# A change to a kernel

A Trainium2 kernel in Tile. Each change is traced through the code before it is run; then its result is given, and at the end why.

## The reference

~~~python
import math
import jax, jax.numpy as jnp
from jax import lax
import numpy as np
D_MODEL = 1024
BATCH = 1
SEQ = 512
DEPTH = 1
D_RNN = D_MODEL // 2
N_RNN_BLOCKS = 8
RNN_BLOCK = D_RNN // N_RNN_BLOCKS
CONV_WIDTH = 4
CONV_LEFT = 2
LRU_C = 8.0
N_ATTN_HEADS = 8
HEAD_DIM = 64
D_ATTN = N_ATTN_HEADS * HEAD_DIM
DILATED_PATTERNS = ((128, 1), (512, 4), (2048, 16))
Q_BLOCK = 128
N_BUCKETS = 32
MAX_DISTANCE = 1024
D_MIX = D_RNN + D_ATTN
D_IN = 2 * D_RNN + 3 * D_ATTN
D_FF = 4 * D_MODEL
EPS = 1e-6
NEG_INF = -1e30
kernel_name = "hybrid_rglru_dilated_attn_block"
def rms_norm(x, g):
    xf = x.astype(jnp.float32)
    y = xf * lax.rsqrt(jnp.mean(xf * xf, axis=-1, keepdims=True) + EPS)
    return (y * g.astype(jnp.float32)).astype(x.dtype)
def t5_bucket(rel):
    nb = N_BUCKETS // 2
    max_exact = nb // 2
    ret = jnp.where(rel > 0, nb, 0)
    n = jnp.abs(rel)
    nf = jnp.maximum(n, 1).astype(jnp.float32)
    large = max_exact + (jnp.log(nf / max_exact) / math.log(MAX_DISTANCE / max_exact)
                         * (nb - max_exact)).astype(jnp.int32)
    large = jnp.minimum(large, nb - 1)
    return ret + jnp.where(n < max_exact, n, large)
def centred_depthwise_conv(x, w, b):
    S = x.shape[1]
    xp = jnp.pad(x, ((0, 0), (CONV_LEFT, CONV_WIDTH - 1 - CONV_LEFT), (0, 0)))
    y = b
    for k in range(CONV_WIDTH):
        y = y + xp[:, k:k + S] * w[k]
    return y
def rg_lru(x, wa, ba, wx, bx, lam, reverse):
    B, S, _ = x.shape
    xb = x.reshape(B, S, N_RNN_BLOCKS, RNN_BLOCK)
    r = jax.nn.sigmoid((jnp.einsum('bsnc,ncd->bsnd', xb, wa).reshape(B, S, D_RNN) + ba).astype(jnp.float32))
    i = jax.nn.sigmoid((jnp.einsum('bsnc,ncd->bsnd', xb, wx).reshape(B, S, D_RNN) + bx).astype(jnp.float32))
    log_a = -LRU_C * jax.nn.softplus(-lam.astype(jnp.float32)) * r
    a = jnp.exp(log_a)
    b_in = jnp.sqrt(-jnp.expm1(2.0 * log_a)) * (i * x.astype(jnp.float32))
    def combine(c1, c2):
        a1, b1 = c1
        a2, b2 = c2
        return a1 * a2, a2 * b1 + b2
    _, h = lax.associative_scan(combine, (a, b_in), reverse=reverse, axis=1)
    return h
def dilated_attention(q, k, v, rel_bias):
    B, S, H, Dh = q.shape
    nb = S // Q_BLOCK
    scale = Dh ** -0.5
    pats = []
    for window, dil in DILATED_PATTERNS:
        half = window // (2 * dil)
        offs = jnp.arange(-half, half + 1, dtype=jnp.int32) * dil
        bias = rel_bias[t5_bucket(offs)].astype(jnp.float32).T
        pats.append((offs, bias))
    q_blocks = q.reshape(B, nb, Q_BLOCK, H, Dh).transpose(1, 0, 2, 3, 4)
    def one_block(args):
        qb, n = args
        pos = n * Q_BLOCK + jnp.arange(Q_BLOCK, dtype=jnp.int32)
        outs, lses = [], []
        for offs, bias in pats:
            kpos = pos[:, None] + offs[None, :]
            valid = (kpos >= 0) & (kpos < S)
            kidx = jnp.clip(kpos, 0, S - 1)
            kg = k[:, kidx]
            vg = v[:, kidx]
            logits = jnp.einsum('bqhd,bqjhd->bhqj', qb, kg).astype(jnp.float32) * scale
            logits = logits + bias[None, :, None, :]
            logits = jnp.where(valid[None, None], logits, NEG_INF)
            lse = jax.nn.logsumexp(logits, axis=-1)
            p = jnp.exp(logits - lse[..., None])
            outs.append(jnp.einsum('bhqj,bqjhd->bqhd', p.astype(v.dtype), vg).astype(jnp.float32))
            lses.append(lse)
        w = jax.nn.softmax(jnp.stack(lses, axis=0), axis=0)
        w = jnp.transpose(w, (0, 1, 3, 2))[..., None]
        o = jnp.sum(w * jnp.stack(outs, axis=0), axis=0)
        return o.astype(q.dtype)
    out = lax.map(one_block, (q_blocks, jnp.arange(nb, dtype=jnp.int32)))
    return out.transpose(1, 0, 2, 3, 4).reshape(B, S, H * Dh)
def setup_inputs(seed: int = 0) -> dict:
    key = jax.random.key(seed)
    ks = jax.random.split(key, 24)
    f32 = jnp.float32
    def nrm(k, shape, s):
        return jax.random.normal(k, shape, f32) * s
    def gain(k, shape):
        return 1.0 + 0.02 * jax.random.normal(k, shape, f32)
    def lam(k):
        u = jax.random.uniform(k, (DEPTH, D_RNN), f32, minval=0.9, maxval=0.999)
        s = u ** (1.0 / LRU_C)
        return jnp.log(s) - jnp.log1p(-s)
    return {
        "x": jax.random.normal(ks[0], (BATCH, SEQ, D_MODEL), f32),
        "attn_norm_g": gain(ks[1], (DEPTH, D_MODEL)),
        "w_in": nrm(ks[2], (DEPTH, D_MODEL, D_IN), D_MODEL ** -0.5),
        "conv_w": nrm(ks[3], (DEPTH, CONV_WIDTH, D_RNN), CONV_WIDTH ** -0.5),
        "conv_b": nrm(ks[4], (DEPTH, D_RNN), 0.01),
        "lru_wa_fwd": nrm(ks[5], (DEPTH, N_RNN_BLOCKS, RNN_BLOCK, RNN_BLOCK), RNN_BLOCK ** -0.5),
        "lru_ba_fwd": nrm(ks[6], (DEPTH, D_RNN), 0.01),
        "lru_wx_fwd": nrm(ks[7], (DEPTH, N_RNN_BLOCKS, RNN_BLOCK, RNN_BLOCK), RNN_BLOCK ** -0.5),
        "lru_bx_fwd": nrm(ks[8], (DEPTH, D_RNN), 0.01),
        "lru_lam_fwd": lam(ks[9]),
        "lru_wa_bwd": nrm(ks[10], (DEPTH, N_RNN_BLOCKS, RNN_BLOCK, RNN_BLOCK), RNN_BLOCK ** -0.5),
        "lru_ba_bwd": nrm(ks[11], (DEPTH, D_RNN), 0.01),
        "lru_wx_bwd": nrm(ks[12], (DEPTH, N_RNN_BLOCKS, RNN_BLOCK, RNN_BLOCK), RNN_BLOCK ** -0.5),
        "lru_bx_bwd": nrm(ks[13], (DEPTH, D_RNN), 0.01),
        "lru_lam_bwd": lam(ks[14]),
        "rel_bias": nrm(ks[15], (N_BUCKETS, N_ATTN_HEADS), 0.5),
        "norm_rnn_g": gain(ks[16], (DEPTH, D_RNN)),
        "norm_attn_g": gain(ks[17], (DEPTH, D_ATTN)),
        "w_out": nrm(ks[18], (DEPTH, D_MIX, D_MODEL), D_MIX ** -0.5),
        "mlp_norm_g": gain(ks[19], (DEPTH, D_MODEL)),
        "w_up": nrm(ks[20], (DEPTH, D_MODEL, D_FF), D_MODEL ** -0.5),
        "w_down": nrm(ks[21], (DEPTH, D_FF, D_MODEL), D_FF ** -0.5),
        "final_norm_g": gain(ks[22], (D_MODEL,)),
    }
def reference(x, attn_norm_g, w_in, conv_w, conv_b,
              lru_wa_fwd, lru_ba_fwd, lru_wx_fwd, lru_bx_fwd, lru_lam_fwd,
              lru_wa_bwd, lru_ba_bwd, lru_wx_bwd, lru_bx_bwd, lru_lam_bwd,
              rel_bias, norm_rnn_g, norm_attn_g, w_out,
              mlp_norm_g, w_up, w_down, final_norm_g):
    B, S, _ = x.shape
    for l in range(DEPTH):
        h = rms_norm(x, attn_norm_g[l])
        proj = h @ w_in[l]
        xr, gate, q, k, v = jnp.split(
            proj, [D_RNN, 2 * D_RNN, 2 * D_RNN + D_ATTN, 2 * D_RNN + 2 * D_ATTN], axis=-1)
        xr = centred_depthwise_conv(xr, conv_w[l], conv_b[l])
        h_f = rg_lru(xr, lru_wa_fwd[l], lru_ba_fwd[l], lru_wx_fwd[l], lru_bx_fwd[l], lru_lam_fwd[l], False)
        h_b = rg_lru(xr, lru_wa_bwd[l], lru_ba_bwd[l], lru_wx_bwd[l], lru_bx_bwd[l], lru_lam_bwd[l], True)
        y_rnn = (h_f + h_b).astype(x.dtype) * jax.nn.gelu(gate)
        qh = q.reshape(B, S, N_ATTN_HEADS, HEAD_DIM)
        kh = k.reshape(B, S, N_ATTN_HEADS, HEAD_DIM)
        vh = v.reshape(B, S, N_ATTN_HEADS, HEAD_DIM)
        y_attn = dilated_attention(qh, kh, vh, rel_bias)
        mix = jnp.concatenate([rms_norm(y_rnn, norm_rnn_g[l]), rms_norm(y_attn, norm_attn_g[l])], axis=-1)
        x = x + mix @ w_out[l]
        h = rms_norm(x, mlp_norm_g[l])
        x = x + jnp.square(jax.nn.relu(h @ w_up[l])) @ w_down[l]
    return rms_norm(x, final_norm_g)
_drawn_inputs = setup_inputs
def setup_inputs(seed=0):
    import zlib
    import numpy as np
    out = dict(_drawn_inputs(seed))
    spreads = {}
    factors = {'lru_ba_fwd': 41.056,
     'lru_bx_fwd': 31.713,
     'lru_ba_bwd': 41.651,
     'lru_bx_bwd': 30.773,
     'norm_rnn_g': 74.933,
     'norm_attn_g': 79.315,
     'mlp_norm_g': 14.172,
     'final_norm_g': 22.615}
    for name, (base, spread) in spreads.items():
        noise = np.random.default_rng([zlib.crc32(name.encode()), seed]).standard_normal(out[name].shape)
        drawn = base * np.exp(spread * noise) if base else spread * noise
        out[name] = __import__('jax').numpy.asarray(drawn.astype(out[name].dtype))
    for name, factor in factors.items():
        out[name] = (out[name] * factor).astype(out[name].dtype)
    return out
~~~

## The kernel

This version passes the check below. Parts that the changes do not touch are left out, as marked.

~~~python
import math
from collections import deque
from contextlib import ExitStack
import numpy as np
import concourse.bass as bass
import concourse.tile as tile
from concourse import mybir
from concourse._compat import with_exitstack
from concourse.masks import make_identity
FT = mybir.dt.float32
FR = mybir.dt.float32r
AF = mybir.ActivationFunctionType
OP = mybir.AluOpType
P = 128
S = 512
D = 1024
KD = D // P
NH = 8
DH = 64
NBUCK = 32
MAXD = 1024
PATTERNS = ((128, 1), (512, 4), (2048, 16))
EPS = 1e-6
LRU_C = 8.0
NEG = -1e30
DFF = 4096
NF = DFF // P
PRE = 4
GA = 4
SC = (24, 26, 28, 30, 32, 34, 40, 42, 48, 50, 56, 58)
HF = NF // 2
NQ = HF // 4
TH = S // 2
VEC = {}
_o = 0
for _n, _w in (("ag", 8), ("w0", 4), ("w1", 4), ("w2", 4), ("w3", 4), ("cb", 4),
               ("ba0", 4), ("bx0", 4), ("ba1", 4), ("bx1", 4), ("lam", 8),
# ... lines 38 to 40 left out
NVEC = _o
# ... lines 42 to 63 left out
def hybrid_kernel(ctx: ExitStack, tc, xw, xT, w_in, w_v, w_out, w_up, w_dn, gates, vecs, rel, onehot, fg, out):
    nc = tc.nc
    consts = ctx.enter_context(tc.tile_pool(name="consts", bufs=1))
    big = ctx.enter_context(tc.tile_pool(name="big", bufs=1))
    stream = ctx.enter_context(tc.tile_pool(name="stream", bufs=3))
    work = ctx.enter_context(tc.tile_pool(name="work", bufs=1))
    dram = ctx.enter_context(tc.tile_pool(name="dram", bufs=1, space=bass.MemoryType.DRAM))
    psum = ctx.enter_context(tc.tile_pool(name="psum", bufs=1, space=bass.MemoryType.PSUM))
    ctx.enter_context(tc.manual_schedule(engines={nc.tensor.engine, nc.scalar.engine, nc.vector.engine, nc.gpsimd.engine}))
    act = nc.scalar.activation
    stt = nc.vector.scalar_tensor_tensor
    NG = 48
    def g_(name, dt=FT, shape=(P, S)):
        return work.tile(list(shape), dt, name=name, tag="g", bufs=NG)
    def small(name, w):
        return work.tile([P, w], FT, name=name, tag="sm%d" % w, bufs=8)
    def ps_(name, tag):
        return psum.tile([P, S], FT, name=name, tag=tag, bufs={"pj": 4, "gs": 2, "et": 2}[tag])
    def f(t):
        return t.bitcast(FT)
    vt = consts.tile([P, NVEC], FT, name="vt")
    nc.scalar.dma_start(vt, vecs)
    def vec(n, i):
        return vt[:, VEC[n] + i:VEC[n] + i + 1]
    ones = consts.tile([P, P], FT, name="ones")
    nc.vector.memset(ones, 1.0)
    epsb = consts.tile([P, 1], FT, name="epsb")
    nc.vector.memset(epsb, EPS)
    ident = consts.tile([P, P], FT, name="ident")
    make_identity(nc, ident)
    mhalf = consts.tile([P, 4], FT, name="mhalf")
    nc.gpsimd.memset(mhalf, -0.5)
    warm = consts.tile([P, 1], FT, name="warm")
    act(warm, epsb, AF.Exp)
    pwarm = ps_("pwarm", "et")
    for _ in range(8):
        nc.tensor.matmul(pwarm[:, :P], lhsT=ones, rhs=ones, start=True, stop=True)
    def softplus_consts():
        ts, tt = nc.gpsimd.tensor_scalar, nc.gpsimd.tensor_tensor
        lam = vt[:, VEC["lam"]:VEC["lam"] + 8]
        e8, sp, z, z2, pl = [small(n, 8) for n in ("e8", "sp8", "z8", "z28", "pl8")]
        cneg = consts.tile([P, 8], FT, name="cneg")
        chalf = consts.tile([P, 8], FT, name="chalf")
        stt(e8, lam, -1.0, lam, op0=OP.mult, op1=OP.max)
        nc.vector.tensor_scalar(sp, lam, -1.0, 0.0, op0=OP.mult, op1=OP.max)
        yield
        act(e8, e8, AF.Exp, scale=-1.0)
# ... lines 111 to 122 left out
        ts(pl, pl, 2.0, None, op0=OP.mult)
        tt(sp, pl, sp, op=OP.add)
        ts(cneg, sp, -LRU_C, None, op0=OP.mult)
        ts(chalf, sp, 0.5 * LRU_C, None, op0=OP.mult)
        yield cneg, chalf
    spc = softplus_consts()
    next(spc)
    chunks = []
    chunks.extend([None] * 3)
    chunks.append(w_in[3])
    for kp in range(4):
        chunks.append(w_v[kp])
    for ct in range(4, 8):
        chunks.append(w_in[ct])
    for p in range(4):
        chunks.append(w_in[8 + p])
        chunks.append(w_in[12 + p])
    for h in range(2):
        for c in range(4):
            chunks.append(w_out[h, c])
    for h in range(2):
        for ff in range(HF):
            chunks.append(w_up[h * HF + ff])
        for a, b in (("11", "s1"), ("s2", "22"), ("s3", "21")):
            for q in range(NQ):
                chunks.extend([(h, a, q), (h, b, q)])
        chunks.extend([(h, "s4", q) for q in range(NQ)])
    C_V, C_G, C_QK, C_WO, C_UP = 4, 8, 12, 20, 28
    CH = HF + 7 * NQ
    raws, splits = {}, {}
    st = {"rc": 0}
    def wblock(h, b, q):
        return w_dn[h, int(b[1]) - 1, (int(b[0]) - 1) * NQ + q]
    plain = deque(i for i, c in enumerate(chunks) if c is not None and not (isinstance(c, tuple) and c[1][0] == "s"))
    def emit_dma():
        if plain:
            i = plain.popleft()
            r = stream.tile([P, 1024], FT, name="wraw", tag="wraw", bufs=3)
            nc.sync.dma_start(r, wblock(*chunks[i]) if isinstance(chunks[i], tuple) else chunks[i])
            raws[i] = r
    def conv_hi(i):
        if i < len(chunks):
            hi = stream.tile([P, 1024], FR, name="whi", tag="whi", bufs=4)
            act(hi, raws[i], AF.Copy)
            splits[i] = (hi,)
    def conv_lo(i):
        if i < len(chunks):
            r = raws.pop(i)
            lo = stream.tile([P, 1024], FR, name="wlo", tag="wlo", bufs=4)
            nc.vector.tensor_tensor(lo, r, f(splits[i][0]), op=OP.subtract)
            splits[i] += (lo,)
            c = chunks[i]
            if isinstance(c, tuple) and c[1][0] == "s":
                nxt = {"s1": ("s2", "22"), "s2": ("s4", "21")}.get(c[1])
                if nxt:
                    nc.gpsimd.dma_start(r, wblock(c[0], nxt[1], c[2]), accum_op=OP.add)
                    raws[C_UP + c[0] * CH + HF + {"s2": 2 * NQ + 2 * c[2], "s4": 6 * NQ + c[2]}[nxt[0]]] = r
            else:
                emit_dma()
    def feed(c, k):
        if k == 2:
            conv_hi(c + 3)
        elif k == 4:
            conv_lo(c + 3)
    def mm3(o, a, b, first, last):
        nc.tensor.matmul(o, lhsT=a[0], rhs=b[0], start=bool(first), stop=False)
        nc.tensor.matmul(o, lhsT=a[0], rhs=b[1], start=False, stop=False)
        nc.tensor.matmul(o, lhsT=a[1], rhs=b[0], start=False, stop=bool(last))
    gwr = {}
    def gate_load(t):
        gwr[t] = g_("gwr")
        nc.sync.dma_start(gwr[t], gates[t])
    h_hi = big.tile([P, KD, S], FR, name="h_hi", tag="bigA")
    h_lo = big.tile([P, KD, S], FR, name="h_lo", tag="bigB")
    XW = S + 3 * P
    xwt, w3 = [], []
    for k in range(KD):
        if 4 <= k < 7:
            xwt.append(stream.tile([P, 1024], FT, name="wraw", tag="wraw", bufs=3)[:, :XW])
        else:
            xwt.append(work.tile([P, 1024], FT, name="tw", tag="tw", bufs=4)[:, :XW])
        if k == 0:
            nc.sync.dma_start(xwt[0][:, :S], xw[0][:, :S])
            nc.sync.dma_start(xwt[0][:, S:], xw[0][:, S:])
        else:
            nc.sync.dma_start(xwt[k], xw[k])
    sqx = {}
    def cvx(k):
        x, w = xwt[k][:, :S], xwt[k][:, S:]
        act(h_hi[:, k, :], x, AF.Copy, scale=vec("ag", k))
        hi, lo = g_("w3h", FR), g_("w3l", FR)
        if k == 0:
            nc.vector.tensor_copy(hi[:, :3 * P], w)
        else:
            act(hi[:, :3 * P], w, AF.Copy)
        stt(h_lo[:, k, :], x, vec("ag", k), f(h_hi)[:, k, :], op0=OP.mult, op1=OP.subtract)
        nc.vector.tensor_tensor(lo[:, :3 * P], w, f(hi)[:, :3 * P], op=OP.subtract)
        w3.append((hi, lo))
    def sq(k):
        sqx[k] = g_("sqx")
        act(sqx[k], xwt[k][:, :S], AF.Square)
    def addsq(k):
        nc.vector.tensor_tensor(sqx[0], sqx[0], sqx.pop(k), op=OP.add)
    cvx(0)
    next(spc)
# ... lines 228 to 240 left out
    def hk(k):
        return (h_hi[:, k, :], h_lo[:, k, :])
    def wk(c, k):
        if c < 3:
            return tuple(t[:, c * P:(c + 1) * P] for t in w3[k])
        hi, lo = splits[c]
        return (hi[:, k * P:(k + 1) * P], lo[:, k * P:(k + 1) * P])
    def fan(t, c, n, w):
        base = t[:, c:c + 1]
        return bass.AP(tensor=base.tensor, offset=base.offset, ap=[base.ap[0]] + ([[1, n]] if n > 1 else []) + [[0, w]])
    def rows_of(cols, tag):
        pr = ps_("prow", tag)
        for tt in range(4):
            nc.tensor.transpose(pr[:, tt * P:(tt + 1) * P], cols(tt), ident)
        return pr
    def rstd_cols(ssc, n):
        v = small("rv", 4)
        nc.vector.tensor_scalar(v, ssc, 1.0 / n, EPS, op0=OP.mult, op1=OP.add)
        r = consts.tile([P, 4], FT, name="rcol_%d" % st["rc"])
        st["rc"] += 1
        nc.gpsimd.tensor_tensor(r, v, mhalf, op=OP.pow)
        return r
    def row_tile(cols, tag):
        pr = rows_of(lambda tt: fan(cols, tt, 1, P), tag)
        r = g_("rrow")
        act(r, pr, AF.Copy)
        return r
    def col_sums(ss, tag):
        pc = ps_("pcs", tag)
        for tt in range(4):
            nc.tensor.matmul(pc[:, tt:tt + 1], lhsT=ss[:, tt * P:(tt + 1) * P], rhs=ones[:, 0:1], start=True, stop=True)
        return pc[:, 0:4]
    pxr = {t: ps_("pxr", "pj") for t in range(3)}
    for k in range(KD):
        if k == KD - 1:
            rcol = rstd_cols(col_sums(sqx[0], "et"), D)
        if k == 0:
            for i, (a, b) in enumerate(((0, 0), (0, 1), (1, 0))):
                for t in range(3):
                    nc.tensor.matmul(pxr[t], lhsT=wk(t, 0)[a], rhs=hk(0)[b], start=i == 0, stop=False)
            continue
        for t in range(3):
            mm3(pxr[t], wk(t, k), hk(k), False, k == KD - 1)
    relt = consts.tile([NBUCK + 1, NH], FT, name="relt")
    nc.scalar.dma_start(relt, rel)
    oht = [work.tile([NBUCK + 1, S], FT, name="oht", tag="g", bufs=NG) for _ in range(2)]
    for i in range(2):
        nc.scalar.dma_start(oht[i], onehot[:, i * S:(i + 1) * S])
    nbd = dram.tile([NH, 2 * S], FT, name="nbd")
    def bias_prep():
        for i in range(2):
            pbz = ps_("pbias", "pj")
            nc.tensor.matmul(pbz[0:NH, :], lhsT=relt, rhs=oht[i], start=True, stop=True)
            nbs = g_("nbs", shape=(NH, S))
            nc.vector.tensor_scalar(nbs, pbz[0:NH, :], -1.0, None, op0=OP.mult)
            nc.scalar.dma_start(nbd[:, i * S:(i + 1) * S], nbs)
    tws = {}
    def load_tw(h):
        t = work.tile([P, 1024], FT, name="tw", tag="tw", bufs=4)[:, :896]
        ap = bass.AP(tensor=nbd.tensor, offset=nbd.offset + h * 2 * S, ap=[[1, P], [1, 896]])
        nc.sync.dma_start(t, ap)
        tws[h] = t
    xc, xch, xcl, gt = {}, {}, {}, {}
    gwt, gact = {}, {}
    def gate_weights(t):
        raw = gwr.pop(t)
        hi, lo = g_("gwh", FR), g_("gwl", FR)
        act(hi, raw, AF.Copy)
        nc.gpsimd.tensor_tensor(lo, raw, f(hi), op=OP.subtract)
        gwt[t] = (hi, lo)
    xrt = {}
    def conv_a(t, pp):
        xr = g_("xr")
        nc.vector.tensor_tensor(xr, pp, rstd, op=OP.mult)
        c = g_("xc")
        act(c, xr, AF.Identity, scale=vec("w2", t), bias=vec("cb", t))
        xrt[t], xc[t] = xr, c
    def conv_b(t):
        xr, c = xrt.pop(t), xc[t]
        stt(c[:, 2:], xr[:, :S - 2], vec("w0", t), c[:, 2:], op0=OP.mult, op1=OP.add)
        stt(c[:, 1:], xr[:, :S - 1], vec("w1", t), c[:, 1:], op0=OP.mult, op1=OP.add)
        stt(c[:, :S - 1], xr[:, 1:], vec("w3", t), c[:, :S - 1], op0=OP.mult, op1=OP.add)
    def conv_h(t):
        xch[t] = g_("xch", FR)
        act(xch[t], xc[t], AF.Copy)
    def conv_c(t):
        xcl[t] = g_("xcl", FR)
        nc.vector.tensor_tensor(xcl[t], xc[t], f(xch[t]), op=OP.subtract)
    def lru_gate(t, m):
        hi, lo = gwt[t]
        pg = ps_("pg", "pj")
        sl = slice(m * P, (m + 1) * P)
        mm3(pg, (hi[:, sl], lo[:, sl]), (xch[t], xcl[t]), True, True)
        o = g_("ga")
        act(o, pg, AF.Sigmoid, bias=vec(("ba0", "bx0", "ba1", "bx1")[m], t))
        gact[t, m] = o
    def lru_x(t):
        for m in (1, 3):
            o = gact[t, m]
            nc.vector.tensor_tensor(o, o, xc[t], op=OP.mult)
        del gwt[t], xc[t], xch[t], xcl[t]
    lru_a, lru_t = {}, {}
    def lru_exp(t):
        for d in range(2):
            r = gact[t, 2 * d]
            a = g_("la")
            act(a, r, AF.Exp, scale=cneg[:, d * 4 + t:d * 4 + t + 1])
            act(r, r, AF.Tanh, scale=chalf[:, d * 4 + t:d * 4 + t + 1])
            lru_a[t, d] = a
    def lru_sqrt(t):
        for d in range(2):
            act(gact[t, 2 * d], gact[t, 2 * d], AF.Sqrt)
    def lru_gelu(t):
        act(gt[t], gt[t], AF.Gelu_apprx_tanh)
    def scan_ops(t):
        hs = []
        def one(d):
            def pre():
                r, ix, a = gact[t, 2 * d], gact.pop((t, 2 * d + 1)), lru_a[t, d]
                stt(r, a, 1.0, r, op0=OP.add, op1=OP.mult)
                nc.vector.tensor_tensor(ix, ix, r, op=OP.mult)
                hs.append(ix)
            def run():
                r, ix, a = gact.pop((t, 2 * d)), hs.pop(), lru_a.pop((t, d))
                if d == 0:
                    nc.vector.tensor_tensor_scan(r, a, ix, 0.0, op0=OP.mult, op1=OP.add)
                else:
                    nc.vector.tensor_tensor_scan(r[:, ::-1], a[:, ::-1], ix[:, ::-1], 0.0, op0=OP.mult, op1=OP.add)
                hs.append(r)
            return [pre, run]
        ops = one(0)
        p1, r1 = one(1)
        def pre1():
            keep = hs.pop()
            p1()
            hs.append(keep)
            hs[0], hs[1] = hs[1], hs[0]
        def keep_hs():
            r1()
            scanned[t] = hs
        return ops + [pre1, keep_hs]
    scanned = {}
    def scan_ops_end(t):
        def both():
            hs, g = scanned.pop(t), gt.pop(t)
            nc.vector.tensor_tensor(hs[0], hs[0], hs[1], op=OP.add)
            nc.vector.tensor_tensor(g, g, hs[0], op=OP.mult)
            yrnn[t] = g
        return both
    ycat = {}
    ssy = {}
    pend = {}
    def y_sq(y, half):
        pend[half] = g_("ysq")
        act(pend[half], y, AF.Square)
    def y_add(half):
        q = pend.pop(half)
        if half in ssy:
            nc.vector.tensor_tensor(ssy[half], ssy[half], q, op=OP.add)
        else:
            ssy[half] = q
    def y_hi(k, y):
        ycat[k] = (g_("yh", FR), g_("yl", FR))
        act(ycat[k][0], y, AF.Copy, scale=vec("yg", k))
    def y_lo(k, y):
        hi, lo = ycat[k]
        stt(lo, y, vec("yg", k), f(hi), op0=OP.mult, op1=OP.subtract)
    yrnn = {}
    rr = {}
    rc = {}
    def rnn_cols():
        rc[0] = rstd_cols(col_sums(ssy[0], "et"), S)
    def rnn_rows():
        rr[0] = row_tile(rc[0], "et")
    def rnn_scaled(*ts):
        for t in ts:
            nc.vector.tensor_tensor(yrnn[t], yrnn[t], rr[0], op=OP.mult)
    def rnn_split(*ts):
        for t in ts:
            y_hi(t, yrnn[t])
        for t in ts:
            y_lo(t, yrnn.pop(t))
    def proj_thunks(c, tag, done):
        o = {}
        def mk(k):
            def run():
                if k == 0:
                    o["p"] = ps_("pp", tag)
                mm3(o["p"], wk(c, k), hk(k), k == 0, k == KD - 1)
                feed(c, k)
                if k == KD - 1:
                    done(o["p"])
            return run
        return [mk(k) for k in range(KD)]
    def gate_evac(t, p):
        g = g_("gt")
        nc.vector.tensor_tensor(g, p, rstd, op=OP.mult)
        gt[t] = g
    def weave(main, sub, first, step):
        for n, th in enumerate(main):
            th()
            if sub and n >= first and (n - first) % step == 0:
                sub.popleft()()
    pxr[3] = ps_("pxr", "pj")
    def xmm(ks):
        for k in ks:
            mm3(pxr[3], wk(3, k), hk(k), k == 0, k == KD - 1)
    for i in (3, 4, 5):
        conv_hi(i)
    for i in (3, 4, 5):
        conv_lo(i)
    for t in range(4):
        gate_weights(t)
    cneg, chalf = next(spc)
    xmm((0,))
    rstd = row_tile(rcol, "et")
    conv_a(0, pxr[0])
    conv_a(1, pxr[1])
    xmm((1, 2, 3, 4))
    conv_b(0)
    conv_h(0)
    conv_a(2, pxr[2])
    xmm((5, 6))
    conv_c(0)
    conv_b(1)
    conv_h(1)
    xmm((7,))
    conv_a(3, pxr[3])
    conv_c(1)
    scans = deque()
    def lru_hooks(n):
        m = n - GA
        if m in (11, 12, 14, 15):
            lru_x({11: 0, 12: 1, 14: 2, 15: 3}[m])
        if m in (12, 13, 20, 22):
            lru_exp({12: 0, 13: 1, 20: 2, 22: 3}[m])
        if m in (16, 17, 27, 28):
            t = {16: 0, 17: 1, 27: 2, 28: 3}[m]
            lru_sqrt(t)
            scans.extend(scan_ops(t)[:4])
        if n in SC:
            scans.popleft()()
    pv = {}
    vtag = {0: "et", 2: "gs", 3: "gs", 1: "et"}
    steps = [(k, tt) for k in range(KD) for tt in (0, 2, 3, 1)]
    for n, (k, tt) in enumerate(steps):
        c = C_V + k // 2
        if k == 0:
            pv[tt] = ps_("pv", vtag[tt])
        hi, lo = splits[c]
        sl = slice((k % 2) * S, (k % 2 + 1) * S)
        tsl = slice(tt * P, (tt + 1) * P)
        mm3(pv[tt], (h_hi[:, k, tsl], h_lo[:, k, tsl]), (hi[:, sl], lo[:, sl]), k == 0, k == KD - 1)
        if n >= 16:
            feed(c, n % 8)
        if n in (8, 11, 14):
            conv_hi({8: 6, 11: 7, 14: 8}[n])
        if n in (9, 12, 15):
            conv_lo({9: 6, 12: 7, 15: 8}[n])
        if n >= GA and n < GA + 12 and (n - GA) % 3:
            t, m = (n - GA) // 3, 2 * ((n - GA) % 3 - 1)
            lru_gate(t, m)
            lru_gate(t, m + 1)
        if n == 0:
            conv_b(2)
            conv_h(2)
        if n == 2:
            conv_b(3)
            conv_c(2)
        if n == GA + 1:
            conv_h(3)
            conv_c(3)
        lru_hooks(n)
        if n == 18:
            bias_prep()
            load_tw(0)
            load_tw(1)
    vs = big.tile([P, 4, S], FT, name="vs", tag="bigC")
    last = [scan_ops_end(t) for t in range(4)]
    def gate_done(t):
        def run(p):
            gate_evac(t, p)
        return run
    gsteps = [th for t in range(4) for th in proj_thunks(C_G + t, "pj", gate_done(t))]
    for n, th in enumerate(gsteps):
        th()
        lru_hooks(32 + n)
        if n in (7, 9, 15, 17):
            tt = {7: 0, 9: 2, 15: 3, 17: 1}[n]
            act(vs[:, tt, :], pv[tt], AF.Copy, scale=rcol[:, tt:tt + 1])
        if n >= 8 and n % 8 == 3:
            lru_gelu(n // 8 - 1)
    qs, ks = {}, {}
    def q_evac(p, pp):
        t = g_("qraw")
        stt(t[:, ::-1], pp, -(DH ** -0.5), rstd, op0=OP.mult, op1=OP.mult)
        qs[p] = t
    def k_evac(p, pp):
        t = g_("kraw")
        nc.vector.tensor_tensor(t, pp, rstd, op=OP.mult)
        ks[p] = t
    et, en, zs = {}, {}, {}
    psq = {}
    def att_s(p, qt):
        c0 = P * qt
        psq[p] = [ps_("ps", "gs") for _ in range(2)]
        for e in range(2):
            r = slice(64 * e, 64 * e + 64)
            nc.tensor.matmul(psq[p][e], lhsT=qs[p][r, c0:c0 + P], rhs=ks[p][r, :], start=True, stop=True)
    def att_e(p, qt):
        if qt == 0:
            en[2 * p], en[2 * p + 1] = [], []
            zs[p] = small("zz", 8)
        pss = psq.pop(p)
        c0 = P * qt
        for e in range(2):
            h = 2 * p + e
            t = g_("e")
            mn = small("mn", 1)
            nc.vector.tensor_tensor_reduce(t, pss[e], tws[h][:, c0:c0 + S], 1.0, 3.0e38, OP.add, OP.min, mn)
            act(t, t, AF.Exp, scale=-1.0, bias=mn, accum_out=zs[p][:, 2 * qt + e:2 * qt + e + 1])
            en[h].append(t)
        if qt == 3:
            del qs[p], ks[p], tws[2 * p], tws[2 * p + 1]
    def att_t(h, jt):
        pt = ps_("pt", "et")
        for qt in range(4):
            nc.tensor.transpose(pt[:, qt * P:(qt + 1) * P], en[h][qt][:, jt * P:(jt + 1) * P], ident)
        t = g_("ett")
        act(t, pt, AF.Copy)
        et[h, jt] = t
        if jt == 3:
            del en[h]
    pav, zrow, rzbs = {}, {}, {}
    def att_z(p):
        rz = small("rz", 8)
        nc.vector.reciprocal(rz, zs.pop(p))
        rzb = g_("rzb")
        nc.vector.tensor_copy(rzb, fan(rz, 0, 8, DH))
        rzbs[p] = rzb
    def att_r(p):
        rzb = rzbs.pop(p)
        pr = rows_of(lambda tt: rzb[:, tt * P:(tt + 1) * P], "et")
        zrow[p] = g_("zrow")
        act(zrow[p], pr, AF.Copy)
    def att_av(p, jts):
        if 0 in jts:
            pav[p] = ps_("pav", "pj")
        for jt in jts:
            for e in range(2):
                a = slice(64 * e, 64 * e + 64)
                h = 2 * p + e
                nc.tensor.matmul(pav[p][a, :], lhsT=vs[:, jt, h * DH:(h + 1) * DH], rhs=et.pop((h, jt)),
                                 start=jt == 0, stop=jt == 3)
        if 3 in jts:
            y = g_("yp")
            nc.vector.tensor_tensor(y[:, ::-1], pav.pop(p), zrow.pop(p), op=OP.mult)
            y_sq(y, 1)
            y_hi(4 + p, y)
            y_lo(4 + p, y)
            y_add(1)
    def q_thunks(p, is_k, tag="pj"):
        c = C_QK + 2 * p + is_k
        o = {}
        def mk(k):
            def run():
                if k == 0:
                    o["p"] = ps_("pqk", tag)
                mm3(o["p"], wk(c, k), hk(k), k == 0, k == KD - 1)
                feed(c, k)
                if k == KD - 1:
                    (k_evac if is_k else q_evac)(p, o["p"])
            return run
        return [mk(k) for k in range(KD)]
    x1 = {}
    def wok(c, j, k):
        hi, lo = splits[c]
        sl = slice((j * 4 + k) * P, (j * 4 + k + 1) * P)
        return hi[:, sl], lo[:, sl]
    def wo_thunks(half, c2):
        c = C_WO + half * 4 + c2
        o = {}
        def mk(j, k):
            def run():
                if k == 0:
                    o["p"] = ps_("pwo", "pj")
                mm3(o["p"], wok(c, j, k), ycat[half * 4 + k], k == 0, k == 3)
                feed(c, 4 * j + k)
                if k == 3:
                    cc = 2 * c2 + j
                    nc.vector.tensor_tensor(x1[cc], x1[cc], o["p"], op=OP.add)
            return run
        return [mk(j, k) for j in range(2) for k in range(4)]
    for n, th in enumerate(q_thunks(0, 0) + q_thunks(0, 1)):
        th()
        if n == 3:
            lru_gelu(3)
        if n in (1, 5):
            scans.popleft()()
    fillers = deque()
    def fill(n):
        for _ in range(n):
            if fillers and fillers[0] is None:
                fillers.popleft()
                load_x()
            if fillers:
                fillers.popleft()()
    for p in range(1, 4):
        fillers.extend(q_thunks(p, 0) + q_thunks(p, 1))
    fillers.append(None)
    for c2 in range(4):
        fillers.extend(wo_thunks(0, c2))
    def load_x():
        xb = big.tile([P, KD, S], FT, name="x1", tag="bigA")
        for cc in range(KD):
            x1[cc] = xb[:, cc, :]
            nc.sync.dma_start(x1[cc], xT[cc])
    def rnn_end(t):
        last[t]()
    def rnn_sq(t):
        y_sq(yrnn[t], 0)
    for n in range(PRE):
        fill(1)
        if n in (0, 2):
            scans.popleft()()
    assert not scans
    early = {(0, 2): [lambda: rnn_sq(0)],
             (0, 3): [lambda: y_add(0), lambda: rnn_sq(1)],
             (1, 0): [lambda: y_add(0), lambda: rnn_sq(2)],
             (1, 1): [lambda: y_add(0), lambda: rnn_sq(3)],
             (1, 2): [lambda: y_add(0)]}
    late = {(0, 0): [lambda: rnn_end(0)], (0, 1): [lambda: rnn_end(1)],
            (0, 2): [lambda: rnn_end(2)], (0, 3): [lambda: rnn_end(3)],
            (1, 2): [rnn_cols], (1, 3): [rnn_rows, lambda: rnn_scaled(0, 1)],
            (2, 0): [lambda: rnn_split(0, 1), lambda: rnn_scaled(2, 3)],
            (2, 1): [lambda: rnn_split(2, 3)]}
    for i in range(5):
        for u in range(4):
            if i < 4:
                att_s(i, u)
                if u == 0 and i < 3:
                    load_tw(2 * i + 2)
                if u == 2 and i < 3:
                    load_tw(2 * i + 3)
            if i >= 1:
                att_t(2 * i - 2, u)
                att_t(2 * i - 1, u)
            if i < 4:
                att_e(i, u)
            if u == 2 and i >= 1:
                att_av(i - 1, (0, 1))
            if u == 0 and i >= 2:
                att_av(i - 2, (2, 3))
            if u == 0 and i >= 1:
                att_z(i - 1)
            for e in early.pop((i, u), ()):
                e()
            fill(2)
            if u == 1 and i >= 1:
                att_r(i - 1)
            fill(2)
            for e in late.pop((i, u), ()):
                e()
    fill(8)
    assert not fillers and not scans
    h2h = big.tile([P, KD, S], FR, name="h2h", tag="bigB")
    h2l = big.tile([P, KD, S], FR, name="h2l", tag="bigC")
    pw = {}
    tags = ["gs", "gs", "pj", "pj", "pj", "pj", "et", "et"]
    def wo_b(cc, k):
        c = C_WO + 4 + cc // 2
        if k == 0:
            pw[cc] = ps_("pwo", tags[cc])
        mm3(pw[cc], wok(c, cc % 2, k), ycat[4 + k], k == 0, k == 3)
    def wo_x(cc):
        t = g_("wot")
        nc.vector.tensor_tensor(t, pw[cc], rr[1], op=OP.mult)
        nc.vector.tensor_tensor(x1[cc], x1[cc], t, op=OP.add)
        act(h2h[:, cc, :], x1[cc], AF.Copy, scale=vec("mg", cc))
    def wo_l(cc):
        stt(h2l[:, cc, :], x1[cc], vec("mg", cc), f(h2h)[:, cc, :], op0=OP.mult, op1=OP.subtract)
    c = C_WO + 4
    wo_b(0, 0)
    wo_b(0, 1)
    conv_hi(c + 3)
    att_av(3, (2, 3))
    wo_b(0, 2)
    for k in range(3):
        wo_b(1, k)
    wo_b(2, 0)
    conv_lo(c + 3)
    cs = col_sums(ssy[1], "et")
    rc1 = rstd_cols(cs, S)
    wo_b(2, 1)
    wo_b(2, 2)
    wo_b(0, 3)
    wo_b(1, 3)
    rr[1] = row_tile(rc1, "et")
    conv_hi(c + 4)
    wo_b(2, 3)
    wo_x(0)
    wo_x(1)
    conv_lo(c + 4)
    wo_l(0)
    for k in range(4):
        wo_b(3, k)
    wo_x(2)
    wo_l(1)
    conv_hi(c + 5)
    wo_x(3)
    wo_l(2)
    for k in range(4):
        wo_b(4, k)
    conv_lo(c + 5)
    wo_x(4)
    wo_l(3)
    for k in range(4):
        wo_b(5, k)
    conv_hi(c + 6)
    wo_x(5)
    conv_lo(c + 6)
    wo_l(4)
    for k in range(4):
# ... lines 764 to 776 left out
    def x1_transpose(tt, n):
        pt = ps_("pxt", "gs")
        for j in range(4):
            nc.tensor.transpose(pt[:, j * P:(j + 1) * P], x1[4 * n + j][:, tt * P:(tt + 1) * P], ident)
        t = g_("x1n")
        act(t, pt, AF.Copy)
        x1n[tt, n] = t
        s = small("ssn", 1)
# ... lines 785 to 787 left out
        if n == 1:
            r = consts.tile([P, 1], FT, name="r2_%d" % tt)
# ... lines 790 to 794 left out
    def h2k(k):
        return (h2h[:, k, :], h2l[:, k, :])
    def up_evac(ff, p):
# ... lines 798 to 801 left out
        if ff >= HF // 2:
            k = ff - HF // 2
            q, c = k // 2, slice((k % 2) * TH, (k % 2 + 1) * TH)
            if k % 2 == 0:
                for n in ("s1", "s2", "s3", "22"):
# ... lines 807 to 809 left out
            e, s2, s3, s4 = [opa[n, q][:, c] for n in ("s1", "s2", "s3", "22")]
            nc.vector.tensor_tensor(e, a22, a21, op=OP.subtract)
            stt(s2, a11, -1.0, e, op0=OP.mult, op1=OP.subtract)
            nc.vector.tensor_tensor(s3, a11, a21, op=OP.subtract)
            stt(s4, s2, -1.0, a12, op0=OP.mult, op1=OP.subtract)
    def a_parts(w, q):
        if w in ("s1", "s2", "s3", "22"):
            return [(slice(0, S), opa[w, q])]
        t, cs = {"11": (0, slice(0, TH)), "21": (HF // 2, slice(0, TH)), "s4": (HF // 2, slice(TH, S))}[w]
        return [(slice(j * TH, (j + 1) * TH), raw_a[t + 2 * q + j][:, cs]) for j in range(2)]
    def a_hi(w, q):
        if w == "s1":
            t = work.tile([P, 1024], FR, name="tw", tag="tw", bufs=4)
            hi, lo = t[:, :S], t[:, S:]
        else:
            hi, lo = g_("ah", FR), g_("al", FR)
        for c, src in a_parts(w, q):
            act(hi[:, c], src, AF.Copy)
        opsplit[w, q] = (hi, lo)
    def a_lo(w, q):
        hi, lo = opsplit[w, q]
        for c, src in a_parts(w, q):
            nc.vector.tensor_tensor(lo[:, c], src, f(hi)[:, c], op=OP.subtract)
        if w in ("s1", "s2", "s3", "22"):
            del opa[w, q]
        else:
            for j in range(2):
                if w == "11":
                    raw_a.pop(2 * q + j)
                elif w == "s4":
                    raw_a.pop(HF // 2 + 2 * q + j)
    sso, xf = {}, {}
    def fin_half(tt, n):
        s = small("sso", 1)
        scr = g_("scr")
        act(scr, x1n[tt, n], AF.Square, accum_out=s)
        sso[tt, n] = s
    def fin(tt):
        r = small("rf", 1)
        nc.vector.tensor_tensor(r, sso[tt, 0], sso[tt, 1], op=OP.add)
        act(r, r, AF.Sqrt, scale=1.0 / D, bias=epsb)
        nc.vector.reciprocal(r, r)
        o = g_("ot")
        act(o, xf[tt], AF.Copy, scale=r)
        nc.scalar.dma_start(out[tt * P:(tt + 1) * P, S:], o)
        o = g_("ot")
        stt(o, x1n[tt, 0], r, fgt[0], op0=OP.mult, op1=OP.mult)
        nc.sync.dma_start(out[tt * P:(tt + 1) * P, 0:S], o)
    def fin_other(tt):
        fin_half(tt, 1)
        xf[tt] = g_("xf")
        nc.vector.tensor_tensor(xf[tt], x1n[tt, 1], fgt[1], op=OP.mult)
    def load_s1(half, ts):
        for q in range(NQ):
            t = ts[:, q, :]
            nc.sync.dma_start(t, wblock(half, "11", q))
            nc.gpsimd.dma_start(t, wblock(half, "12", q), accum_op=OP.add)
            raws[C_UP + half * CH + HF + 2 * q + 1] = t
    def load_s3(half, q):
        t = work.tile([P, 1024], FT, name="tw", tag="tw", bufs=4)
        nc.sync.dma_start(t, wblock(half, "12", q))
        nc.gpsimd.dma_start(t, wblock(half, "22", q), accum_op=OP.add)
        raws[C_UP + half * CH + HF + 4 * NQ + 2 * q] = t
    ts = None
    nr2 = {}
    for half in range(2):
        c0 = C_UP + half * CH
# ... lines 877 to 895 left out
        for ff in range(start, HF):
# ... lines 897 to 909 left out
            if ff == 11 - 8 * half:
                if half == 0:
                    ts = big.tile([P, NQ, 1024], FT, name="ts", tag="bigA")
                    for tt in range(4):
                        nr2[tt] = consts.tile([P, 1], FT, name="nr2_%d" % tt)
                        nc.vector.tensor_scalar(nr2[tt], r2[tt], -1.0, None, op0=OP.mult)
                load_s1(half, ts)
        def add(src, i, tt, n):
            g = 2 * i + tt
            stt(x1n[g, n], src, (nr2 if n == 1 else r2)[g], x1n[g, n], op0=OP.mult, op1=OP.add)
# ... lines 920 to 945 left out
        def dmm(j, dst, tt, k2):
            _, w, q = seq[j]
            hi, lo = splits[cd + j]
            sl = slice(k2 * S, (k2 + 1) * S)
            ah, al = opsplit[w, q]
            tsl = slice(k2 * TH + tt * P, k2 * TH + (tt + 1) * P)
            mm3(dst[tt], (ah[:, tsl], al[:, tsl]), (hi[:, sl], lo[:, sl]), q == 0 and k2 == 0, q == NQ - 1 and k2 == 1)
        def dfeed(j, m):
            if m == 0:
                conv_hi(cd + j + 3)
            elif m == 1:
                conv_lo(cd + j + 3)
            elif m == 2 and todo:
                a_hi(*todo[0])
            elif m == 3 and todo:
                a_lo(*todo.popleft())
# ... lines 962 to 1006 left out
def kernel(**inputs):
# ... lines 1008 to 1012 left out
    def cols(v):
        return v.reshape(-1, P).T
# ... lines 1015 to 1043 left out
    feed, args = {}, []
    for n, arr in arrs.items():
        feed["in_%s_dram" % n] = arr
        args.append(nc.dram_tensor("in_%s_dram" % n, arr.shape, mybir.dt.from_np(arr.dtype),
                                   kind="ExternalInput").ap())
    args.append(nc.dram_tensor("out_0_dram", (S, D), FT, kind="ExternalOutput").ap())
# ... lines 1050 to 1054 left out
~~~

## The check

Each version is built for the chip and then run in the instruction-level simulator with its race detector on. The run must end, and the outputs must be finite and agree with the reference within bounds. A version can fail by a data race, a semaphore race, a deadlock, NaN or inf, wrong values, a read of memory that it has not written, or a refusal by the build. The simulator fills memory that was never written with NaN and refuses most reads of bytes that still belong to an earlier tile. Tile gives a tile its slot at its first write; tiles of one tag take their slots in the order in which the code first writes them, while other ready work may be reordered; a deadlock over slots is found when the kernel is built.

## Change 1, to the kernel above

~~~diff
--- before.py
+++ after.py
@@ -25,7 +25,7 @@
 NEG = -1e30
 DFF = 4096
 NF = DFF // P
-PRE = 4
+PRE = 6
 GA = 4
 SC = (24, 26, 28, 30, 32, 34, 40, 42, 48, 50, 56, 58)
 HF = NF // 2
@@ -135,8 +135,8 @@
     for ct in range(4, 8):
         chunks.append(w_in[ct])
     for p in range(4):
+        chunks.append(w_in[12 + p])
         chunks.append(w_in[8 + p])
-        chunks.append(w_in[12 + p])
     for h in range(2):
         for c in range(4):
             chunks.append(w_out[h, c])
@@ -183,6 +183,11 @@
         if k == 2:
             conv_hi(c + 3)
         elif k == 4:
+            conv_lo(c + 3)
+    def feed_q(c, k):
+        if k == 1:
+            conv_hi(c + 3)
+        elif k == 5:
             conv_lo(c + 3)
     def mm3(o, a, b, first, last):
         nc.tensor.matmul(o, lhsT=a[0], rhs=b[0], start=bool(first), stop=False)
@@ -445,21 +450,24 @@
     def xmm(ks):
         for k in ks:
             mm3(pxr[3], wk(3, k), hk(k), k == 0, k == KD - 1)
-    for i in (3, 4, 5):
-        conv_hi(i)
-    for i in (3, 4, 5):
-        conv_lo(i)
-    for t in range(4):
-        gate_weights(t)
+    conv_hi(3)
+    conv_lo(3)
+    gate_weights(0)
+    conv_hi(4)
+    gate_weights(1)
     cneg, chalf = next(spc)
     xmm((0,))
     rstd = row_tile(rcol, "et")
     conv_a(0, pxr[0])
     conv_a(1, pxr[1])
+    gate_weights(2)
+    conv_lo(4)
     xmm((1, 2, 3, 4))
     conv_b(0)
     conv_h(0)
     conv_a(2, pxr[2])
+    gate_weights(3)
+    conv_hi(5)
     xmm((5, 6))
     conv_c(0)
     conv_b(1)
@@ -502,12 +510,14 @@
             lru_gate(t, m)
             lru_gate(t, m + 1)
         if n == 0:
+            conv_lo(5)
             conv_b(2)
-            conv_h(2)
         if n == 2:
             conv_b(3)
+        if n == GA + 1:
+            conv_h(2)
             conv_c(2)
-        if n == GA + 1:
+        if n == GA + 2:
             conv_h(3)
             conv_c(3)
         lru_hooks(n)
@@ -530,23 +540,44 @@
             act(vs[:, tt, :], pv[tt], AF.Copy, scale=rcol[:, tt:tt + 1])
         if n >= 8 and n % 8 == 3:
             lru_gelu(n // 8 - 1)
-    qs, ks = {}, {}
+    raw, sp = {}, {}
+    halves = (slice(0, 64), slice(64, 128))
     def q_evac(p, pp):
-        t = g_("qraw")
+        t = raw[p, 0] = g_("qraw")
         stt(t[:, ::-1], pp, -(DH ** -0.5), rstd, op0=OP.mult, op1=OP.mult)
-        qs[p] = t
     def k_evac(p, pp):
-        t = g_("kraw")
+        t = raw[p, 1] = g_("kraw")
         nc.vector.tensor_tensor(t, pp, rstd, op=OP.mult)
-        ks[p] = t
+    def s_hi(p, is_k, e):
+        t = sp[p, is_k, "h", e] = g_("kh" if is_k else "qs", FR)
+        own, other = halves[e], halves[1 - e]
+        act(t[own], raw[p, is_k][own], AF.Copy)
+        if is_k:
+            nc.sync.dma_start(f(t)[other], f(t)[own])
+    def s_lo(p, is_k, e):
+        hi = sp[p, is_k, "h", e]
+        own, other = halves[e], halves[1 - e]
+        if is_k:
+            t = sp[p, 1, "l", e] = g_("kl", FR)
+            nc.vector.tensor_tensor(t[own], raw[p, 1][own], f(hi)[own], op=OP.subtract)
+            nc.sync.dma_start(f(t)[other], f(t)[own])
+        else:
+            nc.vector.tensor_tensor(hi[other], raw[p, 0][own], f(hi)[own], op=OP.subtract)
+        if e == 1:
+            del raw[p, is_k]
     et, en, zs = {}, {}, {}
     psq = {}
     def att_s(p, qt):
         c0 = P * qt
         psq[p] = [ps_("ps", "gs") for _ in range(2)]
         for e in range(2):
-            r = slice(64 * e, 64 * e + 64)
-            nc.tensor.matmul(psq[p][e], lhsT=qs[p][r, c0:c0 + P], rhs=ks[p][r, :], start=True, stop=True)
+            if p == 0:
+                r = halves[e]
+                nc.tensor.matmul(psq[p][e], lhsT=raw[p, 0][r, c0:c0 + P], rhs=raw[p, 1][r, :], start=True, stop=True)
+            else:
+                q = sp[p, 0, "h", e][:, c0:c0 + P]
+                nc.tensor.matmul(psq[p][e], lhsT=q, rhs=sp[p, 1, "h", e], start=True, stop=False)
+                nc.tensor.matmul(psq[p][e], lhsT=q, rhs=sp[p, 1, "l", e], start=False, stop=True)
     def att_e(p, qt):
         if qt == 0:
             en[2 * p], en[2 * p + 1] = [], []
@@ -561,7 +592,12 @@
             act(t, t, AF.Exp, scale=-1.0, bias=mn, accum_out=zs[p][:, 2 * qt + e:2 * qt + e + 1])
             en[h].append(t)
         if qt == 3:
-            del qs[p], ks[p], tws[2 * p], tws[2 * p + 1]
+            if p:
+                for e in range(2):
+                    del sp[p, 0, "h", e], sp[p, 1, "h", e], sp[p, 1, "l", e]
+            else:
+                del raw[0, 0], raw[0, 1]
+            del tws[2 * p], tws[2 * p + 1]
     def att_t(h, jt):
         pt = ps_("pt", "et")
         for qt in range(4):
@@ -571,7 +607,7 @@
         et[h, jt] = t
         if jt == 3:
             del en[h]
-    pav, zrow, rzbs = {}, {}, {}
+    pav, zrow, rzbs, y_rest = {}, {}, {}, {}
     def att_z(p):
         rz = small("rz", 8)
         nc.vector.reciprocal(rz, zs.pop(p))
@@ -583,6 +619,9 @@
         pr = rows_of(lambda tt: rzb[:, tt * P:(tt + 1) * P], "et")
         zrow[p] = g_("zrow")
         act(zrow[p], pr, AF.Copy)
+    def att_y(p):
+        y_lo(4 + p, y_rest.pop(p))
+        y_add(1)
     def att_av(p, jts):
         if 0 in jts:
             pav[p] = ps_("pav", "pj")
@@ -597,17 +636,16 @@
             nc.vector.tensor_tensor(y[:, ::-1], pav.pop(p), zrow.pop(p), op=OP.mult)
             y_sq(y, 1)
             y_hi(4 + p, y)
-            y_lo(4 + p, y)
-            y_add(1)
+            y_rest[p] = y
     def q_thunks(p, is_k, tag="pj"):
-        c = C_QK + 2 * p + is_k
+        c = C_QK + 2 * p + 1 - is_k
         o = {}
         def mk(k):
             def run():
                 if k == 0:
                     o["p"] = ps_("pqk", tag)
                 mm3(o["p"], wk(c, k), hk(k), k == 0, k == KD - 1)
-                feed(c, k)
+                feed_q(c, k)
                 if k == KD - 1:
                     (k_evac if is_k else q_evac)(p, o["p"])
             return run
@@ -625,13 +663,13 @@
                 if k == 0:
                     o["p"] = ps_("pwo", "pj")
                 mm3(o["p"], wok(c, j, k), ycat[half * 4 + k], k == 0, k == 3)
-                feed(c, 4 * j + k)
+                feed_q(c, 4 * j + k)
                 if k == 3:
                     cc = 2 * c2 + j
                     nc.vector.tensor_tensor(x1[cc], x1[cc], o["p"], op=OP.add)
             return run
         return [mk(j, k) for j in range(2) for k in range(4)]
-    for n, th in enumerate(q_thunks(0, 0) + q_thunks(0, 1)):
+    for n, th in enumerate(q_thunks(0, 1) + q_thunks(0, 0)):
         th()
         if n == 3:
             lru_gelu(3)
@@ -646,7 +684,7 @@
             if fillers:
                 fillers.popleft()()
     for p in range(1, 4):
-        fillers.extend(q_thunks(p, 0) + q_thunks(p, 1))
+        fillers.extend(q_thunks(p, 1) + q_thunks(p, 0))
     fillers.append(None)
     for c2 in range(4):
         fillers.extend(wo_thunks(0, c2))
@@ -659,21 +697,39 @@
         last[t]()
     def rnn_sq(t):
         y_sq(yrnn[t], 0)
+    def scaled(t):
+        return lambda: rnn_scaled(t)
+    def hi(t):
+        return lambda: y_hi(t, yrnn[t])
+    def lo(t):
+        return lambda: y_lo(t, yrnn.pop(t))
+    def end(t):
+        return lambda: rnn_end(t)
+    def sq_(t):
+        return lambda: rnn_sq(t)
+    def add():
+        y_add(0)
+    plan = {(0, 0, 2): [sq_(0), add], (0, 0, 3): [end(1)],
+            (0, 1, 1): [sq_(1)],
+            (0, 2, 3): [add],
+            (1, 0, 2): [end(2)], (1, 0, 4): [sq_(2)],
+            (1, 1, 0): [add], (1, 1, 2): [end(3)], (1, 1, 4): [sq_(3)],
+            (1, 2, 0): [add], (1, 2, 2): [rnn_cols], (1, 3, 1): [rnn_rows],
+            (1, 3, 3): [scaled(0)], (1, 3, 4): [scaled(1), hi(0), hi(1)],
+            (2, 1, 2): [lo(0), lo(1)], (2, 1, 3): [scaled(2), scaled(3), hi(2), hi(3)], (2, 2, 2): [lo(2), lo(3)]}
+    for i in range(3):
+        for key, (is_k, fn, e) in {(0, 2): (1, s_hi, 0), (0, 3): (1, s_hi, 1), (1, 0): (1, s_lo, 0), (1, 1): (1, s_lo, 1),
+                                   (2, 2): (0, s_hi, 0), (2, 3): (0, s_hi, 1), (3, 0): (0, s_lo, 0), (3, 1): (0, s_lo, 1)}.items():
+            plan.setdefault((i,) + key, []).append(lambda fn=fn, a=(i + 1, is_k, e): fn(*a))
+    def beside(*key):
+        for e in plan.pop(key, ()):
+            e()
     for n in range(PRE):
         fill(1)
         if n in (0, 2):
             scans.popleft()()
     assert not scans
-    early = {(0, 2): [lambda: rnn_sq(0)],
-             (0, 3): [lambda: y_add(0), lambda: rnn_sq(1)],
-             (1, 0): [lambda: y_add(0), lambda: rnn_sq(2)],
-             (1, 1): [lambda: y_add(0), lambda: rnn_sq(3)],
-             (1, 2): [lambda: y_add(0)]}
-    late = {(0, 0): [lambda: rnn_end(0)], (0, 1): [lambda: rnn_end(1)],
-            (0, 2): [lambda: rnn_end(2)], (0, 3): [lambda: rnn_end(3)],
-            (1, 2): [rnn_cols], (1, 3): [rnn_rows, lambda: rnn_scaled(0, 1)],
-            (2, 0): [lambda: rnn_split(0, 1), lambda: rnn_scaled(2, 3)],
-            (2, 1): [lambda: rnn_split(2, 3)]}
+    rnn_end(0)
     for i in range(5):
         for u in range(4):
             if i < 4:
@@ -689,20 +745,25 @@
                 att_e(i, u)
             if u == 2 and i >= 1:
                 att_av(i - 1, (0, 1))
+            if u == 0 and i >= 1:
+                att_z(i - 1)
             if u == 0 and i >= 2:
                 att_av(i - 2, (2, 3))
-            if u == 0 and i >= 1:
-                att_z(i - 1)
-            for e in early.pop((i, u), ()):
-                e()
-            fill(2)
+            beside(i, u, 0)
+            fill(1)
+            beside(i, u, 1)
+            fill(1)
             if u == 1 and i >= 1:
                 att_r(i - 1)
-            fill(2)
-            for e in late.pop((i, u), ()):
-                e()
+            if u == 0 and i >= 2:
+                att_y(i - 2)
+            beside(i, u, 2)
+            fill(1)
+            beside(i, u, 3)
+            fill(1)
+            beside(i, u, 4)
     fill(8)
-    assert not fillers and not scans
+    assert not fillers and not plan
     h2h = big.tile([P, KD, S], FR, name="h2h", tag="bigB")
     h2l = big.tile([P, KD, S], FR, name="h2l", tag="bigC")
     pw = {}
@@ -724,6 +785,7 @@
     wo_b(0, 1)
     conv_hi(c + 3)
     att_av(3, (2, 3))
+    att_y(3)
     wo_b(0, 2)
     for k in range(3):
         wo_b(1, k)
~~~

### Trace

1. Hunks in order.
 - `PRE` 4→6: two more filler thunks before attention.
 - `chunks`: `w_in[12+p]` now precedes `w_in[8+p]`.
 - `feed_q`: conversion at k = 1 and 5 (tags whi, wlo, wraw).
 - Prologue: `conv_hi/lo(3..5)` and `gate_weights` spread out.
 - V loop: `conv_lo(5)` at n=0; `conv_h/c(2)` at n=5, `conv_h/c(3)` at n=6.
 - `raw`, `sp`, `s_hi`, `s_lo`: up to six FR tiles of tag g per pair, and SBUF-to-SBUF DMAs on sync.
 - `att_s`: for p≥1, two 128-row FR matmuls per bank of tag gs.
 - `att_e`: dels. `att_y`, `y_rest`: `y_lo`/`y_add` deferred.
 - `q_thunks`, `wo_thunks`: new chunk index and `feed_q`.
 - `plan`/`beside` replace `early`/`late`; `att_z` goes ahead of `att_av`; the final assert names `plan`.

2. Do K and Q still get their own weights? The list now holds K at C_QK+2p = 12+2p and Q at 13+2p. `c = C_QK + 2 * p + 1 - is_k` gives 12 for (0, K), 13 for (0, Q) and 19 for (3, Q). K thunks are also issued first, so chunks are consumed as 12, 13, …, 19. The indices agree.

3. Does the prologue use any split before it exists?
 - `xmm((0,))` needs `splits[3]` with both halves: `conv_hi(3)` and `conv_lo(3)` stand above it.
 - V step n=0 unpacks `splits[4]`: `conv_lo(4)` stands before `xmm((1,2,3,4))`.
 - Chunk 5 is first read at n=8: `conv_hi(5)` precedes the loop and `conv_lo(5)` runs at n=0.
 - `conv_hi(6)` at n=8 needs `raws[6]`. The first loads are in lines left out, but the old code called `conv_hi(3..5)` before any printed emission, so three raws were there, and `conv_lo(3)` emits the next.
 - `lru_gate(0)` at n=5 reads `xch[0]`, `xcl[0]`, made in the prologue. t=2 is first read at n=11 and t=3 at n=14, after n=5 and n=6. `gate_weights(3)` precedes the loop.

 Every producer comes first.

4. Can whi or wlo (4 slots) stall for ever? `feed_q(c,1)` writes chunk c+3 into the slot of chunk c−1, whose last matmul is k=7 of the previous thunk group, earlier on TensorE. At c=12 that is chunk 15 over 11; at c=19, 22 over 18; at c=23, 26 over 22. The tail then calls `conv_hi(27)`. `conv_lo(c+3)` at k=5 emits the DMA three chunks ahead into the slot it has just read. Each wait points backwards.

5. Does the new attention product give q·k? For e=0, the q tile holds hi in partitions 0–63 (`act(t[own], …)`) and q−hi in 64–127 (`hi[other]`). kh holds hi(k) in both halves, the second by `dma_start(f(t)[other], f(t)[own])`; kl holds the remainder in both halves likewise. The two accumulating matmuls sum (qh+ql)·kh and (qh+ql)·kl: all four products over 64 features. For e=1 the halves swap, and every half is still covered. The columns keep the reversal made in `q_evac`.

6. Operand legality. In `s_lo` for Q both SBUF inputs start at `own`, one quadrant; only the output starts 64 partitions away. The Trainium skill on VectorE treats input and output start quadrants separately and names two inputs in different quadrants as the hang, so this form avoids it. The DMA goes through `f(t)` on both sides. The skill on DMA says a float32r destination always casts and that casts need GpSimd; with both views FT this is a plain copy, legal from sync. Could the build object that an FR operand has bytes written through an FT view? The bytes copied were already written as FR by ScalarE or VectorE; the Trainium skill does not say whether the builder checks the copying writer. This stays as a residual risk.

7. Are the thunks finished when `s_hi` reads `raw`? PRE leaves 6 thunks done. At (0,0) the second fill is thunk 8, `k_evac(1)`; `beside(0,0,2)` then runs `s_hi(1,1,0)`. Thunk 16, `q_evac(1)`, is the second fill of (0,2), followed by `beside(0,2,2)`. With 16 fills per i, i=1 has thunks 24 and 32 there, and i=2 has 40 and 48. The last `s_lo` is at (i,3,1), before `att_s(i+1,0)`. Every byte of kh, kl and q is therefore written first, under tracked tiles.

8. Does the RNN `plan` order hold? `rnn_end(0)` precedes `sq_(0)`, `add` at (0,0,2). Then `sq_(1)` at (0,1,1) and `add` at (0,2,3); `sq_(2)` at (1,0,4) and `add` at (1,1,0); `sq_(3)` at (1,1,4) and `add` at (1,2,0). `pend[0]` is never overwritten before its pop, and `rnn_cols` follows at (1,2,2). The rnn entries of `ycat` end with `lo(2)`, `lo(3)` at (2,2,2). The first `wo_thunks` thunk is number 49, the third fill of (2,2), directly after. `load_x` overwrites bigA there, after thunk 48, the last reader of `h_hi`. All keys lie within u 0–3, slots 0–4, so `assert not plan` holds. Scans: 12+2+2 = 16 pops for 16 ops. The later `def add(src, …)` rebinds the name, but `plan` holds the earlier function object.

9. Does tag g overflow its 48 slots, with engines in fixed order?
 - Start of i=0: rstd 1, yrnn 4, scanned 6, raw 2 = 13.
 - End of i=0: rstd 1, yrnn 4, scanned 4, ssy 1, e 8, sp[1] 6 = 24.
 - Within i=1 the peak is about 38.
 - End of i=1: rstd, rr, yrnn 4, yh 2, zrow, ett 4, e 8, sp[2] 6 = 27.
 - i=2, u=0 ends near 32–33; u=1 adds ett 2, e 2, kl 2 less raw 1, and yh 2, giving about 40; u=2 adds ett 2 and e 2 = 44 before `att_av(1,(0,1))` gives back 4.
 - i=3 starts near 30 and stays at or below about 40.

 The peak of 44 is under 48, so every first write finds a slot whose last reader was issued earlier.

10. PSUM. `att_s(i,u)` takes both gs banks after `att_e(i,u-1)` read them; the added second matmul is same-queue, same bank, with the first starting the group. In the attention loop users of et are each evacuated right after issue, and pj holds at most pav, one projection and one in evacuation.

11. `att_y`: `att_av(i-2,(2,3))` sets `y_rest` and `pend[1]` at u=0, and `att_y(i-2)` consumes both in the same u. For p=3, `att_y(3)` follows `att_av(3,(2,3))` and precedes `col_sums(ssy[1])` and `wo_b(0,3)`. `att_z` ahead of `att_av` reads only `zs[i-1]`, finished in the previous i.

12. Weighing. No certain fault was found. The riskiest new access is the DMA-filled other half of kh and kl read by 128-row matmuls; `nc.sync.dma_start(f(t)[other], f(t)[own])` in both `s_hi` and `s_lo` closes it. Slot room in tag g is the next nearest margin (44 of 48). The FT view feeding an FR operand leaves some chance of a build refusal. The forecast is a pass.

Verdict before the run: it passes the check (chance of passing: 77 in 100).

### Result

The version passed the check. It also gave the right result on a Trainium2 chip.

## Why change 1 passed

A near version gave wrong values:

~~~text
output 0 (1, 512, 1024): relative error 9.067e-02 (under 2e-2 is asked for); farthest at (0, 23, 930): -30.87925148010254 for -4.683901786804199
~~~

From that version to this one:

~~~diff
--- before.py
+++ after.py
@@ -710,5 +710,5 @@
     def add():
         y_add(0)
-    plan = {(0, 0, 2): [sq_(0)], (0, 0, 3): [end(1)],
+    plan = {(0, 0, 2): [sq_(0), add], (0, 0, 3): [end(1)],
             (0, 1, 1): [sq_(1)],
             (0, 2, 3): [add],
~~~

Most fragile is the RNN sum of squares. `y_sq` stores each square under one key, `pend[half]`, and `y_add` pops it. All four RNN squares use half 0, so each needs its own add before the next square. In this version `plan` gives `[sq_(0), add]` at (0, 0, 2), then `sq_(1)` at (0, 1, 1) and `add` at (0, 2, 3). `sq_(2)` and `sq_(3)` are followed by adds at (1, 1, 0) and (1, 2, 0), so four squares meet four adds before `rnn_cols` at (1, 2, 2). `beside` runs them in that order.

The near version has only `[sq_(0)]`. `sq_(1)` then rebinds `pend[0]`; the first `add`, at (0, 2, 3), starts `ssy[0]` from square 1, and square 0 is lost. Three adds still find a square each, so no KeyError arises, and the lost tile was written, so neither NaN nor a refused read arises. `rnn_cols` divides a sum over 384 of the 512 channels by S, so the row factor comes out too large: finite wrong values, as its message reports (9.067e-02 against 2e-2). That message names no line, but this is the only line that differs. The deciding rule comes from the code.

The trace in hindsight. Step 8 decided it: it pairs every square with its add and says "`pend[0]` is never overwritten before its pop", which a recount confirms. Step 9's "The peak of 44 is under 48" overcounts by one: `rr[0]` is last read by `scaled(3)` at (2,1,3), so the tally at i=2, u=2 is 43; the margin holds either way. The result settles step 6's doubt: the build accepts `f(t)` copies filling the halves of FR tiles, and the simulator and the chip both gave right values with them. Step 3 rests partly on left-out lines for the first three raws.

To carry over. When a schedule of producer and consumer calls that share one dictionary key is rewritten, list the calls in run order and check that each stored value is popped before the next store, since a lost one raises nothing.
